# A change to a kernel

A Trainium2 kernel in Tile for eight cores. Each change is traced through the code before it is run; then its result is given, and at the end why.

## The inputs

From the reference program:

~~~python
D_MODEL = 4096
BATCH = 1
SEQ = 256
DEPTH = 1
CHUNK = 64
WINDOW = 128
WIN_CHUNKS = WINDOW // CHUNK
ATTN_HEAD_DIM = 128
ATTN_Q_HEADS = D_MODEL // 256
ATTN_KV_HEADS = ATTN_Q_HEADS // 4
ATTN_WIDTH = ATTN_Q_HEADS * ATTN_HEAD_DIM
KV_WIDTH = ATTN_KV_HEADS * ATTN_HEAD_DIM
HGRN_HEADS = D_MODEL // 256
HGRN_EXPAND = 128
HGRN_HEAD_V = 128
HGRN_WIDTH = HGRN_HEADS * HGRN_EXPAND
HGRN_V_WIDTH = HGRN_HEADS * HGRN_HEAD_V
SPLITS = (ATTN_WIDTH, KV_WIDTH, KV_WIDTH, ATTN_WIDTH,
          HGRN_WIDTH, HGRN_WIDTH, HGRN_V_WIDTH, HGRN_V_WIDTH,
          D_MODEL, D_MODEL)
N_IN = int(sum(SPLITS))
SPLIT_POINTS = tuple(int(p) for p in np.cumsum(SPLITS)[:-1])
EPS = 1e-6
kernel_name = "hybrid_swa_sink_hgrn2_gated_merge"
_drawn_inputs = setup_float32
def setup_float32(seed: int = 0) -> dict:
    key = jax.random.key(0)
    ks = jax.random.split(key, 10)
    f32 = jnp.float32
    x = jax.random.normal(ks[0], (BATCH, SEQ, D_MODEL), f32)
    norm_gain = 1.0 + 0.02 * jax.random.normal(ks[1], (DEPTH, D_MODEL), f32)
    w_in = jax.random.normal(ks[2], (DEPTH, D_MODEL, N_IN), f32) * D_MODEL ** -0.5
    attn_sinks = 0.5 * jax.random.normal(ks[3], (DEPTH, ATTN_Q_HEADS), f32)
    lb_logits = jax.random.normal(ks[4], (DEPTH + 1, HGRN_WIDTH), f32)
    hgrn_norm_gain = 1.0 + 0.02 * jax.random.normal(ks[5], (DEPTH, HGRN_V_WIDTH), f32)
    w_up_attn = jax.random.normal(ks[6], (DEPTH, ATTN_WIDTH, D_MODEL), f32) * ATTN_WIDTH ** -0.5
    w_up_hgrn = jax.random.normal(ks[7], (DEPTH, HGRN_V_WIDTH, D_MODEL), f32) * HGRN_V_WIDTH ** -0.5
    w_out = jax.random.normal(ks[8], (DEPTH, D_MODEL, D_MODEL), f32) * D_MODEL ** -0.5
    final_norm_gain = 1.0 + 0.02 * jax.random.normal(ks[9], (D_MODEL,), f32)
    return {"x": x, "norm_gain": norm_gain, "w_in": w_in, "attn_sinks": attn_sinks,
            "lb_logits": lb_logits, "hgrn_norm_gain": hgrn_norm_gain,
            "w_up_attn": w_up_attn, "w_up_hgrn": w_up_hgrn, "w_out": w_out,
            "final_norm_gain": final_norm_gain}
def setup_float32(seed=0):
    import zlib
    import numpy as np
    out = dict(_drawn_inputs(seed))
    spreads = {}
    factors = {'norm_gain': 5.871, 'attn_sinks': 8.0, 'hgrn_norm_gain': 8.0, 'final_norm_gain': 2.81}
    for name, (base, spread) in spreads.items():
        noise = np.random.default_rng([zlib.crc32(name.encode()), seed]).standard_normal(out[name].shape)
        drawn = base * np.exp(spread * noise) if base else spread * noise
        out[name] = __import__('jax').numpy.asarray(drawn.astype(out[name].dtype))
    for name, factor in factors.items():
        out[name] = (out[name] * factor).astype(out[name].dtype)
    return out
def setup_inputs():
    return {k: jnp.asarray(v).astype(jnp.bfloat16) for k, v in setup_float32(0).items()}
~~~

## The kernel

This version passes the check below.

~~~python
import numpy as np
import concourse.bass as bass
from concourse import mybir
from concourse.masks import make_identity
from concourse.libnrt import PhysicalAddress, get_dma_mask_from_physical, logical_to_physical_core_id
BF = mybir.dt.bfloat16
F32 = mybir.dt.float32
U8 = mybir.dt.uint8
ALU = mybir.AluOpType
ACT = mybir.ActivationFunctionType
AX = mybir.AxisListType
C8 = ("core_a", "core_b", "hbm")
EPS = 1e-6
SCALE = 128 ** -0.5
LEVELS = [64, 32, 16, 8, 4, 2, 1]
def input_shard_spec():
    return {
        "x": (None, None, C8),
        "norm_gain": (None, C8),
        "w_out": (None, None, C8),
        "final_norm_gain": (C8,),
        "attn_sinks": (None, C8),
        "lb_logits": (None, C8),
        "hgrn_norm_gain": (None, C8),
        "w_up_attn": (None, None, C8),
        "w_up_hgrn": (None, None, C8),
    }
def _level_masks():
    s = np.arange(128)[:, None]
    t = np.arange(128)[None, :]
    m = np.zeros((128, len(LEVELS) + 2, 64), np.uint8)
    for i, h in enumerate(LEVELS):
        right = (np.arange(128) // h) % 2 == 1
        m[:, i] = ((s // (2 * h) == t // (2 * h)) & ((s // h) % 2 == 0))[:, right]
    m[:, len(LEVELS):] = np.eye(128, dtype=np.uint8).reshape(128, 2, 64)
    return m
def kernel(tc, ins, outs):
    nc = tc.nc
    ET = mybir.EngineType
    SP, VE, SE, TE, PL = ET.SP, ET.DVE, ET.Activation, ET.PE, ET.Pool
    V, S, P, PE, SY = nc.vector, nc.scalar, nc.gpsimd, nc.tensor, nc.sync
    x = ins["x"][0]
    w_in = ins["w_in"][0]
    out = outs[0][0]
    pidv = V.partition_id()
    masks_d = nc.inline_tensor(_level_masks(), name="masks_d")
    G8 = [list(range(8))]
    with (
        tc.sbuf_pool(name="cst", bufs=1) as c,
        tc.sbuf_pool(name="strm", bufs=6) as strm,
        tc.sbuf_pool(name="tmp", bufs=2) as tmp,
        tc.psum_pool(name="pj", bufs=3) as pj,
        tc.psum_pool(name="sm", bufs=3) as smp,
        tc.psum_pool(name="po", bufs=2) as po,
    ):
        ev_kv = c.tile([128, 8, 256], BF, name="ev_kv")
        ev_a = c.tile([128, 8, 512], BF, tag="ev_a", name="ev_a")
        ev_b = c.tile([128, 8, 512], BF, tag="ev_b", name="ev_b")
        ev_y = [c.tile([128, 8, 256], BF, name=f"ev_y{j}") for j in range(4)]
        ev_o = [c.tile([128, 8, n + 2], BF, name=f"ev_o{t}") for t, n in enumerate((512, 262, 262))]
        ev_xa = c.tile([128, 2, 8, 256], BF, tag="ev_xa", name="ev_xa")
        ev_xb = c.tile([128, 8 * 514], BF, tag="ev_xb", name="ev_xb")
        ev_x = [ev_xa[:, 0], ev_xa[:, 1], ev_xb[:, 0:2048].rearrange("p (r n) -> p r n", r=8), ev_xb[:, 2048:4112].rearrange("p (r n) -> p r n", r=8)]
        shared = [ev_xa[:], ev_xb[:]] + [ev_kv[:], ev_a[:], ev_b[:]] + [e[:] for e in ev_y] + [e[:] for e in ev_o]
        ones_b = c.tile([128, 128], BF, name="ones_b")
        V.memset(ones_b[:], 1.0)
        prm = c.tile([4, 128], BF, name="prm")
        prm2 = c.tile([6, 128], BF, name="prm2")
        identb = c.tile([128, 128], BF, name="identb")
        xr = c.tile([128, 2, 512], BF, name="xr")
        xv = x.rearrange("(t p) d -> p t d", p=128)
        make_identity(nc, identb[:])
        wf = [strm.tile([128, 16, 256], BF, tag="w", name=f"wf{i}") for i in range(2)]
        wq = [strm.tile([128, 16, 256], BF, tag="w", name=f"wqb{i}") for i in range(2)]
        wi = [strm.tile([128, 16, 256], BF, tag="w", name=f"wi{i}") for i in range(2)]
        w_in_j = w_in.rearrange("(r j p) n -> j p r n", j=4, p=128)
        def hload(eng, pid, w, col, j, rs=((0, 4), (4, 8))):
            for r, re in rs:
                k = 8 * (j % 2)
                eng.dma_start(out=w[j // 2][:, k + r:k + re, :], in_=w_in_j[j][:, r:re, bass.ds(pid * 256 + col, 256)])
        def xt(k):
            return ev_x[k % 4][:, k // 4, 0:256]
        xres = c.tile([128, 2, 256], BF, name="xres")
        def wload_in(col, ncols, k0, nk, name, parts=1):
            t = strm.tile([128, nk, ncols], BF, tag="w", name=name)
            n = nk // parts
            for i in range(parts):
                k1 = k0 + n * i
                SY.dma_start(out=t[:, n * i:n * i + n, :], in_=w_in[128 * k1:128 * (k1 + n), bass.ds(col, ncols)].rearrange("(k p) n -> p k n", p=128))
            return t
        ones_f = c.tile([128, 128], F32, name="ones_f")
        P.memset(ones_f[:], 1.0)
        epsc = c.tile([128, 2], F32, name="epsc")
        P.memset(epsc[:, 0:1], EPS)
        P.memset(epsc[:, 1:2], 128 * EPS)
        warm = c.tile([128, 2], F32, name="warm")
        S.activation(warm[:], epsc[:], ACT.Sqrt)
        AT = c.tile([128, 4, 128], BF, name="AT")
        P.memset(AT[:], 0.0)
        vmix = c.tile([128, 2, 128], BF, name="vmix")
        P.memset(vmix[:], 0.0)
        masks = c.tile([128, len(LEVELS) + 2, 64], U8, name="masks")
        sinkb = c.tile([128, 2], BF, name="sinkb")
        gainT = c.tile([128, 4], F32, name="gainT")
        mine = [c.tile([128, 258 if j == 3 else 256], BF, name=f"mine{j}") for j in range(4)]
        fps = [po.tile([128, 256], F32, tag="o", name=f"fps{h}") for h in range(2)]
        qps = [pj.tile([128, 256], F32, tag="p", name=f"qps{h}") for h in range(2)]
        def load_gain():
            prm_ps = smp.tile([128, 4], BF, tag="s", name="prm_ps")
            PE.transpose(prm_ps[:], prm[:], identb[0:4, 0:4])
            V.tensor_copy(gainT[:], prm_ps[:])
        prmT = c.tile([128, 6], F32, name="prmT")
        def load_prm2():
            prm2_ps = smp.tile([128, 6], BF, tag="s", name="prm2_ps")
            PE.transpose(prm2_ps[:], prm2[:], identb[0:6, 0:6])
            V.tensor_copy(prmT[:], prm2_ps[:])
        RB = c.tile([128, 256], F32, name="RB")
        RBh = c.tile([128, 256], F32, name="RBh")
        def make_rb():
            rb_ps = smp.tile([128, 256], F32, tag="s", name="rb_ps")
            for i in range(2):
                PE.matmul(rb_ps[:], ones_b[:], dg[:, i, :, :].rearrange("p t n -> p (t n)"), start=i == 0, stop=i == 1)
            V.tensor_scalar(RBh[:], rb_ps[:], 0.5, None, ALU.mult)
            V.tensor_copy(RB[:], rb_ps[:])
        def proj_w(w0, w1, col, hooks={}):
            ps = pj.tile([128, 256], F32, tag="p", name="pj_ps")
            for k in range(32):
                if k in hooks:
                    hooks[k]()
                wt, kk = (w0, k) if w1 is None else ((w0, k) if k < 16 else (w1, k - 16))
                PE.matmul(ps[:], wt[:, kk, col:col + 128], xt(k), start=k == 0, stop=k == 31)
            return ps
        def wpair(col, name, parts=1):
            return [wload_in(col, 256, 0, 16, name + "0", parts), wload_in(col, 256, 16, 16, name + "1", parts)]
        with tc.collective(replica_groups=G8, shared_outs=shared, sems=16) as cc:
            def bcast(dst, src, i):
                n = cc.remote_dma_broadcast_einops(dst, src, remote_sem=cc.sems[i], repeat="R p f -> S p R f")
                cc.wait_inc(cc.sems[i], n, acquire=[dst])
            fg = tmp.tile([128, 2, 256], F32, tag="f2", name="fg", bufs=4)
            kb = c.tile([128, 2, 256], BF, name="kb")
            def f_evac():
                make_rb()
                ft = tmp.tile([128, 2, 256], F32, tag="f2", name="ft", bufs=4)
                for h in range(2):
                    V.tensor_tensor(ft[:, h, :], fps[h][:], RBh[:], ALU.mult)
                    S.activation(ft[:, h, :], ft[:, h, :], ACT.Tanh)
                    V.tensor_scalar(fg[:, h, :], ft[:, h, :], lc1[:, h:h + 1], lc2[:, h:h + 1], ALU.mult, ALU.add)
                    V.tensor_scalar(kb[:, h, :], fg[:, h, :], -1.0, 1.0, ALU.mult, ALU.add)
            def silu_evac(ps, z, r, h):
                V.tensor_tensor(z[:, h, :], ps[:], RBh[:], ALU.mult)
                th = tmp.tile([128, 256], F32, tag="th", name="th")
                S.activation(th[:], z[:, h, :], ACT.Tanh)
                V.scalar_tensor_tensor(r[:, h, :], th[:], 1.0, z[:, h, :], ALU.add, ALU.mult)
            def silu(col, name, dt, parts=1, hooks=({}, {})):
                w = wpair(col, "w" + name, parts)
                r = c.tile([128, 2, 256], dt, name="r" + name)
                z = tmp.tile([128, 2, 256], F32, tag="f2", name="z" + name, bufs=4)
                for h in range(2):
                    silu_evac(proj_w(w[0], w[1], 128 * h, hooks[h]), z, r, h)
                return r
            def x_piece(j):
                V.tensor_scalar(mine[j][:, 0:256], x_ps[j > 0][:, j, :], gainT[:, j:j + 1], None, ALU.mult)
                bcast(ev_x[j], mine[j][:], 12 + j)
            def head_mm(w, pss, j):
                for r4 in (0, 4):
                    for h in range(2):
                        for r in range(r4, r4 + 4):
                            PE.matmul(pss[h][:], w[j // 2][:, 8 * (j % 2) + r, 128 * h:128 * h + 128], ev_x[j][:, r, 0:256], start=j == 0 and r == 0, stop=j == 3 and r == 7)
            def wi_mm(j):
                for r4 in (0, 4):
                    for t in range(2):
                        for r in range(r4, r4 + 4):
                            PE.matmul(vps[t][:], ev_x[j][:, r, 128 * t:128 * t + 128], wi[j // 2][:, 8 * (j % 2) + r, :], start=j == 0 and r == 0, stop=j == 3 and r == 7)
            warm_ps = pj.tile([128, 128], F32, tag="p", name="warm_ps")
            def warm_up(n):
                for i in range(n):
                    PE.matmul(warm_ps[:], ones_b[:], ones_b[:], start=True, stop=True)
            with tc.manual_schedule(engines={TE, VE, SE, SP}):
                SY.dma_start(out=xr[:, :, 0:128], in_=xv[:, :, 0:128])
                SY.dma_start(out=prm[:], in_=ins["norm_gain"][0].rearrange("(k p) -> k p", p=128))
                SY.dma_start(out=xr[:, :, 128:512], in_=xv[:, :, 128:512])
                pida = S.partition_id()
                hload(S, pida, wf, 7168, 0)
                pid = SY.partition_id()
                S.dma_start(out=prm2[0:4, :], in_=ins["lb_logits"][:, :].rearrange("l (h p) -> (l h) p", p=128))
                S.dma_start(out=prm2[4:6, :], in_=ins["hgrn_norm_gain"][0].rearrange("(h p) -> h p", p=128))
                warm_up(18)
                load_gain()
                x_ps = [smp.tile([128, 4, 256], BF, tag="s", name=f"x_ps{i}") for i in range(2)]
                for j in range(4):
                    if j == 1:
                        warm_up(6)
                    for t in range(2):
                        PE.transpose(x_ps[j > 0][:, j, 128 * t:128 * t + 128], xr[:, t, 128 * j:128 * j + 128], identb[:])
                x_piece(0)
                with nc.allow_low_precision(reason="the sum is kept in fp32 and rounded once when it is written"):
                    for t in range(2):
                        jk = tmp.tile([128, 512], BF, tag="jk", name="jk", bufs=1)
                        S.activation(jk[:], xr[:, t, :], ACT.Square, accum_out=mine[3][:, 256 + t:257 + t])
                V.tensor_copy(wq[0][:, 0, 0:1], mine[0][:, 0:1])
                hload(SY, pid, wq, 5120, 0)
                V.tensor_copy(wf[0][:, 8, 0:1], mine[0][:, 0:1])
                hload(SY, pid, wf, 7168, 1, ((0, 4),))
                hload(SY, pid, wi, 9216, 0)
                warm_up(24)
                vps = [pj.tile([128, 256], F32, tag="p", name="vps0"), smp.tile([128, 256], F32, tag="s", name="vps1")]
                for j in range(4):
                    if j < 3:
                        V.tensor_copy(wf[(j + 1) // 2][:, 8 * ((j + 1) % 2) + 4, 0:1], ev_x[j][:, 0, 0:1])
                        x_piece(j + 1)
                        hload(SY, pid, wf, 7168, j + 1, ((4, 8),))
                        hload(SY, pid, wq, 5120, j + 1)
                        hload(SY, pid, wi, 9216, j + 1)
                        if j < 2:
                            hload(SY, pid, wf, 7168, j + 2, ((0, 4),))
                    if j == 1:
                        SY.dma_start(out=masks[:], in_=masks_d[:, :, :])
                        SY.dma_start(out=sinkb[:], in_=ins["attn_sinks"][:, :].to_broadcast([128, 2]))
                    if j == 2:
                        load_prm2()
                    head_mm(wf, fps, j)
                    if j < 3:
                        head_mm(wq, qps, j)
                        wi_mm(j)
                ss = c.tile([128, 2], F32, name="ss")
                V.tensor_reduce(ss[:], ev_x[3][:, :, 256:258].rearrange("p r t -> p t r"), AX.X, ALU.add)
                rs = c.tile([128, 2], F32, name="rs")
                S.activation(rs[:], ss[:], ACT.Sqrt, bias=epsc[:, 0:1], scale=1.0 / 4096)
                V.reciprocal(rs[:], rs[:])
                dg = c.tile([128, 2, 2, 128], BF, name="dg")
                for t in range(2):
                    V.tensor_scalar(dg[:, 0, t, :], identb[:], rs[:, t:t + 1], None, ALU.mult)
                    V.scalar_tensor_tensor(dg[:, 1, t, :], identb[:], rs[:, t:t + 1], dg[:, 0, t, :], ALU.mult, ALU.subtract)
                hg = c.tile([128, 2], F32, name="hg")
                V.tensor_scalar(hg[:], prmT[:, 4:6], 128.0 ** 0.5, None, ALU.mult)
                lb = c.tile([128, 2], F32, name="lb")
                V.tensor_tensor(lb[:], prmT[:, 2:4], prmT[:, 0:2], ALU.subtract)
                S.activation(lb[:], lb[:], ACT.Exp)
                V.tensor_scalar(lb[:], lb[:], 1.0, None, ALU.add)
                V.reciprocal(lb[:], lb[:])
                V.tensor_scalar(lb[:], lb[:], 2.0 ** -63, None, ALU.max)
                lc1 = c.tile([128, 2], F32, name="lc1")
                V.tensor_scalar(lc1[:], lb[:], -0.5, 0.5, ALU.mult, ALU.add)
                lc2 = c.tile([128, 2], F32, name="lc2")
                V.tensor_tensor(lc2[:], lb[:], lc1[:], ALU.add)
            with tc.manual_schedule(engines={TE, SP}):
                f_evac()
                head_mm(wq, qps, 3)
                wi_mm(3)
                qb = c.tile([128, 2, 256], BF, name="rqb")
                zq = tmp.tile([128, 2, 256], F32, tag="f2", name="zqb", bufs=4)
                for h in range(2):
                    silu_evac(qps[h], zq, qb, h)
                gl = tmp.tile([128, 2, 256], F32, tag="f2", name="gl", bufs=4)
                S.activation(gl[:], fg[:], ACT.Ln)
                Gc = c.tile([128, 2, 256], F32, name="Gc")
                for h in range(2):
                    V.tensor_tensor_scan(Gc[:, h, :], ones_f[:, 0:1].to_broadcast([128, 256]), gl[:, h, :], 0.0, ALU.mult, ALU.add)
                Vh = c.tile([128, 2, 256], BF, name="Vh")
                for t in range(2):
                    V.tensor_scalar(Vh[:, t, :], vps[t][:], rs[:, t:t + 1], None, ALU.mult)
                Gf = Gc[:].rearrange("p h t -> p (h t)")
                kf_ = kb[:].rearrange("p h t -> p (h t)")
                qf_ = qb[:].rearrange("p h t -> p (h t)")
                AXc = c.tile([128, 2, 128], BF, name="AXc")
                osq = c.tile([128, 2, 256], BF, name="osq")
                oun = c.tile([128, 2, 256], F32, name="oun")
                def level(li):
                    h = ([128] + LEVELS + [0])[li]
                    if h:
                        nb = 512 // (2 * h)
                        Gv = Gf.rearrange("p (b u) -> p b u", u=2 * h)
                        D = tmp.tile([128, nb, 2 * h], F32, tag="D", name="D")
                        V.tensor_tensor(D[:], Gv, Gv[:, :, h - 1:h].to_broadcast([128, nb, 2 * h]), ALU.subtract)
                        E = tmp.tile([128, nb, 2 * h], BF, tag="E", name="E")
                        S.activation(E[:, :, h:], D[:, :, h:], ACT.Exp)
                        S.activation(E[:, :, :h], D[:, :, :h], ACT.Exp, scale=-1.0)
                        T = tmp.tile([128, nb, 2 * h], BF, tag="T", name="T", bufs=3)
                        V.tensor_tensor(T[:, :, h:], E[:, :, h:], qf_.rearrange("p (b u) -> p b u", u=2 * h)[:, :, h:], ALU.mult)
                        V.tensor_tensor(T[:, :, :h], E[:, :, :h], kf_.rearrange("p (b u) -> p b u", u=2 * h)[:, :, :h], ALU.mult)
                        L = R = T[:].rearrange("p b u -> p (b u)")
                    else:
                        L, R = kf_, qf_
                    if h == 128:
                        aps = smp.tile([128, 2, 128], F32, tag="s", name="ax_ps")
                        for hd in range(2):
                            PE.matmul(aps[:, hd, :], L[:, 256 * hd:256 * hd + 128], R[:, 256 * hd + 128:256 * hd + 256], start=True, stop=True)
                        V.tensor_copy(AXc[:], aps[:])
                    elif h:
                        nbi = 64 // h
                        aps = smp.tile([128, 4, nbi, h], F32, tag="s", name="al_ps")
                        for i in range(4):
                            PE.matmul(aps[:, i], L[:, 128 * i:128 * i + 128], T[:, nbi * i:nbi * i + nbi, h:], start=True, stop=True)
                        mk = masks[:, li - 1, :].rearrange("p (b u) -> p b u", u=h).unsqueeze(1).to_broadcast([128, 4, nbi, h])
                        V.copy_predicated(AT[:].rearrange("p i (b u) -> p i b u", u=2 * h)[:, :, :, h:], mk, aps[:])
                    else:
                        aps = smp.tile([128, 4, 128], F32, tag="s", name="al_ps")
                        for i in range(4):
                            PE.matmul(aps[:, i, :], L[:, 128 * i:128 * i + 128], R[:, 128 * i:128 * i + 128], start=True, stop=True)
                        mk = masks[:, len(LEVELS):, :].rearrange("p a b -> p (a b)").unsqueeze(1).to_broadcast([128, 4, 128])
                        V.copy_predicated(AT[:], mk, aps[:])
                def h_out():
                    o_ps = smp.tile([128, 2, 256], F32, tag="s", name="o_ps")
                    for hd in range(2):
                        hs = slice(128 * hd, 128 * hd + 128)
                        PE.matmul(o_ps[:, hd, 0:128], Vh[:, 0, hs], AT[:, 2 * hd, :], start=True, stop=True)
                        PE.matmul(o_ps[:, hd, 128:256], Vh[:, 1, hs], AT[:, 2 * hd + 1, :], start=True, stop=False)
                        PE.matmul(o_ps[:, hd, 128:256], Vh[:, 0, hs], AXc[:, hd, :], start=False, stop=True)
                    S.activation(osq[:], o_ps[:], ACT.Square)
                    V.tensor_copy(oun[:], o_ps[:])
                def h_norm():
                    n_ps = smp.tile([128, 512], F32, tag="s", name="n_ps")
                    PE.matmul(n_ps[:], ones_b[:], osq[:].rearrange("p h t -> p (h t)"), start=True, stop=True)
                    rn = tmp.tile([128, 2, 256], F32, tag="f2", name="rn", bufs=4)
                    S.activation(rn[:].rearrange("p h t -> p (h t)"), n_ps[:], ACT.Ln, bias=epsc[:, 1:2])
                    S.activation(rn[:], rn[:], ACT.Exp, scale=-0.5)
                    V.tensor_tensor(oun[:], oun[:], rn[:], ALU.mult)
                w = wpair(pid * 256, "wq", 4)
                qa = c.tile([128, 2, 256], BF, name="qa")
                for h in range(2):
                    ps = proj_w(w[0], w[1], 128 * h, ({}, {8: lambda: level(0), 19: lambda: level(1), 30: lambda: level(2)})[h])
                    V.tensor_tensor(qa[:, h, :], ps[:], RB[:], ALU.mult)
                wkv = wload_in(pid % 2 * 512 + pid // 2 * 128 + 2048, 128, 0, 32, "wkv", 2)
                kvm = c.tile([128, 256], BF, name="kvm")
                ps = proj_w(wkv, None, 0, {9: lambda: level(3), 20: lambda: level(4), 31: lambda: level(5)})
                V.tensor_tensor(kvm[:], ps[:], RB[:], ALU.mult)
                bcast(ev_kv[:], kvm[:], 0)
                vt = c.tile([128, 2, 128], BF, name="vt")
                prb = c.tile([128, 4, 128], BF, name="prb")
                pT = c.tile([128, 4, 128], BF, name="pT")
                oa = c.tile([128, 2, 256], F32, name="oa")
                def att1():
                    kv = c.tile([128, 2, 256], BF, name="kv")
                    V.tensor_copy(kv[:], ev_kv[:, bass.ds(pidv // 2 * 2, 2), :])
                    v_ps = smp.tile([128, 2, 128], BF, tag="s", name="v_ps")
                    for t in range(2):
                        PE.transpose(v_ps[:, t, :], kv[:, 1, 128 * t:128 * t + 128], identb[:])
                    V.tensor_copy(vt[:], v_ps[:])
                    V.tensor_copy(vmix[0:64, :, :], v_ps[0:64, :, :])
                    V.tensor_copy(vmix[64:128, 1, :], v_ps[64:128, 0, :])
                    s_ps = smp.tile([128, 4, 128], F32, tag="s", name="s_ps")
                    for hd in range(2):
                        for t in range(2):
                            PE.matmul(s_ps[:, 2 * hd + t, :], qa[:, hd, 128 * t:128 * t + 128], kv[:, 0, 128 * t:128 * t + 128], start=True, stop=True)
                    for hd in range(2):
                        PE.matmul(s_ps[0:64, 2 * hd + 1, 64:128], qa[:, hd, 128:192], kv[:, 0, 64:128], start=True, stop=True)
                    for hd in range(2):
                        V.memset(s_ps[0:64, 2 * hd, 64:128], -1e30)
                    mx = c.tile([128, 4], F32, name="mx")
                    V.tensor_reduce(mx[:], s_ps[:], AX.X, ALU.max)
                    sk = sinkb[:].unsqueeze(2).to_broadcast([128, 2, 2])
                    nm = c.tile([128, 4], F32, name="nm")
                    V.scalar_tensor_tensor(nm[:].rearrange("p (h t) -> p h t", h=2), mx[:].rearrange("p (h t) -> p h t", h=2), SCALE, sk, ALU.mult, ALU.max)
                    V.tensor_scalar(nm[:], nm[:], -1.0, None, ALU.mult)
                    pr = tmp.tile([128, 4, 128], F32, tag="f2", name="pr", bufs=4)
                    den = c.tile([128, 4], F32, name="den")
                    for i in range(4):
                        S.activation(pr[:, i, :], s_ps[:, i, :], ACT.Exp, bias=nm[:, i:i + 1], scale=SCALE, accum_out=den[:, i:i + 1])
                    es = c.tile([128, 4], F32, name="es")
                    V.tensor_tensor(es[:].rearrange("p (h t) -> p h t", h=2), sk, nm[:].rearrange("p (h t) -> p h t", h=2), ALU.add)
                    S.activation(es[:], es[:], ACT.Exp)
                    V.tensor_tensor(den[:], den[:], es[:], ALU.add)
                    V.reciprocal(den[:], den[:])
                    V.tensor_tensor(prb[:], pr[:], den[:].unsqueeze(2).to_broadcast([128, 4, 128]), ALU.mult)
                def att2():
                    pT_ps = smp.tile([128, 4, 128], BF, tag="s", name="pT_ps")
                    for i in range(4):
                        PE.transpose(pT_ps[:, i, :], prb[:, i, :], identb[:])
                    V.tensor_copy(pT[:], pT_ps[:])
                def att3():
                    oa_ps = smp.tile([128, 2, 256], F32, tag="s", name="oa_ps")
                    for hd in range(2):
                        for t in range(2):
                            PE.matmul(oa_ps[:, hd, 128 * t:128 * t + 64], vmix[:, t, :], pT[:, 2 * hd + t, 0:64], start=True, stop=True)
                            PE.matmul(oa_ps[:, hd, 128 * t + 64:128 * t + 128], vt[:, t, :], pT[:, 2 * hd + t, 64:128], start=True, stop=True)
                    V.tensor_copy(oa[:], oa_ps[:])
                za = silu(pid * 256 + 3072, "za", F32, 1, ({10: lambda: level(6), 21: lambda: level(7)}, {0: lambda: level(8), 14: h_out}))
                zb = silu(pid * 256 + 11264, "zb", F32, 1, ({4: h_norm}, {}))
                aT = c.tile([128, 512], BF, name="aT")
                def attn_done():
                    att3()
                    V.tensor_tensor(aT[:].rearrange("p (h t) -> p h t", h=2), oa[:], za[:], ALU.mult)
                    bcast(ev_a[:], aT[:], 1)
                bT = c.tile([128, 512], BF, name="bT")
                for hd in range(2):
                    V.scalar_tensor_tensor(bT[:, 256 * hd:256 * hd + 256], zb[:, hd, :], hg[:, hd:hd + 1], oun[:, hd, :], ALU.mult, ALU.mult)
                bcast(ev_b[:], bT[:], 2)
                tg = [c.tile([128, 4, 256], F32, name=f"tg{i}") for i in range(2)]
                for i, base in enumerate((13312, 17408)):
                    for q in range(2):
                        w = wpair(pid * 512 + (base + 256 * q), f"wg{i}{q}")
                        for h in range(2):
                            ps = proj_w(w[0], w[1], 128 * h, {(0, 0): {4: att1}, (0, 1): {20: att2}, (1, 0): {8: attn_done}}.get((q, h), {}) if i == 0 else {})
                            V.tensor_tensor(tg[i][:, 2 * q + h, :], ps[:], RBh[:], ALU.mult)
                            S.activation(tg[i][:, 2 * q + h, :], tg[i][:, 2 * q + h, :], ACT.Tanh)
            if True:
                fgain = c.tile([128, 2, 256], BF, name="fgain")
                V.tensor_copy(fgain[:, 0, 0:1], tg[0][:, 1, 0:1])
                V.tensor_copy(xres[:, 0, 0:1], tg[0][:, 1, 0:1])
                SY.dma_start(out=fgain[:], in_=ins["final_norm_gain"][:].rearrange("(o h n) -> o h n", o=1, h=2).to_broadcast([128, 2, 256]))
                SY.dma_start(out=xres[:], in_=xv[:, 0, :].rearrange("p (h n) -> p h n", h=2))
                xr2 = c.tile([128, 2, 256], BF, name="xr2")
                V.tensor_copy(xr2[:, 0, 0:1], tg[0][:, 1, 0:1])
                fgh = c.tile([128, 256], BF, name="fgh")
                for h in range(2):
                    SY.dma_start(out=xr2[64 * h:64 * h + 64, :, :], in_=x[128:256, 256 * h:256 * h + 256].rearrange("(i t) n -> t i n", i=2))
                    V.tensor_scalar(fgh[64 * h:64 * h + 64, :], fgain[64 * h:64 * h + 64, h, :], 0.5, None, ALU.mult)
                V.tensor_scalar(xr2[:], xr2[:], 2.0, None, ALU.mult)
                pair = c.tile([128, 128], BF, name="pair")
                for h in range(2):
                    V.tensor_tensor(pair[:, 64 * h:64 * h + 64], identb[:, 0:64], identb[:, 64:128], ALU.add)
                wup = []
                wua = c.tile([128, 2, 8, 512], BF, tag="xr", name="wua")
                for q in range(2):
                    V.tensor_copy(wua[:, q, 0, 0:1], bT[:, 0:1])
                for i, nme in enumerate(("w_up_attn", "w_up_hgrn")):
                    for q in range(2):
                        t = wua[:, q] if i == 0 else strm.tile([128, 8, 512], BF, tag="w", name=f"wup{i}{q}")
                        SY.dma_start(out=t if i == 0 else t[:], in_=ins[nme][0][1024 * q:1024 * q + 1024, :].rearrange("(k p) n -> p k n", p=128))
                        wup.append(t)
                wo = []
                wov = ins["w_out"][0].rearrange("(r j p) n -> j p r n", j=4, p=128)
                for j in range(4):
                    t = c.tile([128, 8, 512], BF, tag="ev_x" + "ab"[j - 2], name=f"wo{j}") if j >= 2 else strm.tile([128, 8, 512], BF, tag="w", name=f"wo{j}")
                    if j < 3:
                        SY.dma_start(out=t[:], in_=wov[j])
                    wo.append(t)
            for j in range(4):
                pab = []
                for i, ev in enumerate((ev_a, ev_b)):
                    ps = pj.tile([128, 256], F32, tag="p", name="up_ps")
                    for k in range(16):
                        PE.matmul(ps[:], wup[2 * i + k // 8][:, k % 8, 128 * j:128 * j + 128], ev[:, k // 2, 256 * (k % 2):256 * (k % 2) + 256], start=k == 0, stop=k == 15)
                    pab.append(ps)
                t1 = tmp.tile([128, 256], F32, tag="t1", name="t1")
                V.scalar_tensor_tensor(t1[:], tg[0][:, j, :], 1.0, pab[0][:], ALU.add, ALU.mult)
                t2 = tmp.tile([128, 256], F32, tag="t2", name="t2")
                V.scalar_tensor_tensor(t2[:], tg[1][:, j, :], 1.0, pab[1][:], ALU.add, ALU.mult)
                ym = c.tile([128, 256], BF, name=f"ym{j}")
                V.tensor_tensor(ym[:], t1[:], t2[:], ALU.add)
                bcast(ev_y[j][:], ym[:], 3 + j)
                if j == 1:
                    V.tensor_copy(wo[3][:, 0, 0:1], ym[:, 0:1])
                    SY.dma_start(out=wo[3][:], in_=wov[3])
            S.activation(warm[:], tg[1][:, 3, 0:2], ACT.Sqrt, bias=epsc[:, 0:1], scale=0.0)
            def to_rank0(*sends):
                for arm in tc.SwitchCoreId([PL]):
                    me = arm.logical % 8
                    first = arm.logical - me
                    phys = [logical_to_physical_core_id(first + r, arm.node_id_4) for r in range(8)]
                    routes = [get_dma_mask_from_physical(p, phys[0]) for p in phys]
                    root = PhysicalAddress.from_phys(phys[0], node_id=arm.node_id_4)
                    for dst, i, c0, c1 in sends:
                        if me:
                            P.memset(dst[:, 1:, c0:c1], 0.0)
                    for dst, i, c0, c1 in sends:
                        if me:
                            cc.remote_dma(dst[:, me, c0:c1], dst[:, 0, c0:c1], remote_sem=cc.sems[i], pid=root.pnc, routing_id=root.rid, dma_engine_mask=routes[me])
                        else:
                            cc.wait_inc(cc.sems[i], sum(bin(m).count("1") for m in routes[1:]), acquire=[dst[:, 1:, c0:c1]])
            for t in (1, 2):
                P.memset(ev_o[t][:, 0, 0:4], 0.0)
                P.memset(ev_o[t][:, 0, 260:264], 0.0)
            st = c.tile([128, 3], F32, name="st")
            ops = {}
            def out_part(i, c0, cn, js):
                if i not in ops:
                    ops[i] = po.tile([128, cn], F32, tag="o", name=f"out_ps{i}")
                for j in js:
                    for r in range(8):
                        PE.matmul(ops[i][:], ev_y[j][:, r, 0:128], wo[j][:, r, c0:c0 + cn], start=j == 0 and r == 0, stop=j == 3 and r == 7)
            def out_full(i):
                c0 = 256 * i
                xn = c.tile([128, 256], F32, name=f"xn{i}")
                V.scalar_tensor_tensor(xn[:], ops[i][:], 0.5, xres[:, i, :], ALU.mult, ALU.add)
                jk = tmp.tile([128, 256], BF, tag="jk", name="jk3", bufs=1)
                with nc.allow_low_precision(reason="the sum is kept in fp32 and rounded once when it is written"):
                    S.activation(jk[:], xn[:], ACT.Square, accum_out=ev_o[0][:, 0, 512 + i:513 + i])
                V.tensor_tensor(ev_o[0][:, 0, c0:c0 + 256], xn[:], fgain[:, i, :], ALU.mult)
                to_rank0((ev_o[0], 7 + i, c0, c0 + 256 + 2 * i))
            def out_half(i, t, c0, cn):
                ps = po.tile([128, cn], F32, tag="o", name=f"out_ps{i}")
                fused = i == 4
                if fused:
                    for h in range(2):
                        PE.matmul(ps[64 * h:64 * h + 64, :], identb[:, 64 * h:64 * h + 64], xr2[:, t - 1, c0:c0 + cn], start=True, stop=False)
                for j in range(4):
                    for r in range(8):
                        for h in range(2):
                            PE.matmul(ps[64 * h:64 * h + 64, :], ev_y[j][:, r, 64 + 64 * t:128 + 64 * t], wo[j][:, r, 256 * h + c0:256 * h + c0 + cn], start=not fused and j == 0 and r == 0, stop=j == 3 and r == 7)
                src = ps
                if not fused:
                    src = c.tile([128, cn], F32, name=f"xn{i}")
                    V.tensor_tensor(src[:], ps[:], xr2[:, t - 1, c0:c0 + cn], ALU.add)
                q = 260 if c0 else 3
                jk = tmp.tile([128, cn], BF, tag="jk", name="jk3", bufs=1)
                with nc.allow_low_precision(reason="the sum is kept in fp32 and rounded once when it is written"):
                    S.activation(jk[:], src[:], ACT.Square, scale=0.5, accum_out=ev_o[t][:, 0, q:q + 1])
                V.tensor_tensor(ev_o[t][:, 0, 4 + c0:4 + c0 + cn], src[:], fgh[:, c0:c0 + cn], ALU.mult)
                return ev_o[t], 7 + i, 4 + c0 if c0 else 0, 264 if c0 else 4 + cn
            def rstd(t, src):
                S.activation(st[:, t:t + 1], src, ACT.Sqrt, bias=epsc[:, 0:1], scale=1.0 / 4096)
                V.reciprocal(st[:, t:t + 1], st[:, t:t + 1])
            def finish0():
                V.tensor_reduce(st[:, 0:1], ev_o[0][:, :, 512:514], AX.XY, ALU.add)
                rstd(0, st[:, 0:1])
                ob = c.tile([128, 2, 8, 256], BF, tag="ev_a", name="ob0")
                for h in range(2):
                    V.tensor_scalar(ob[:, h, :, :], ev_o[0][:, :, 256 * h:256 * h + 256], st[:, 0:1], None, ALU.mult)
                    (S if h else SY).dma_start(out=out[0:128, :].rearrange("p (r h n) -> h p r n", r=8, h=2)[h], in_=ob[:, h, :, :])
            tots = {}
            def total(t, q, start, stop):
                if start:
                    tots[t] = smp.tile([128, 1], F32, tag="s", name=f"tot{t}")
                for r in range(8):
                    PE.matmul(tots[t][:], pair[:], ev_o[t][:, r, q:q + 1], start=start and r == 0, stop=stop and r == 7)
            def finish(t):
                rstd(t, tots[t][:])
                ob = c.tile([128, 8, 256], BF, tag=f"tg{t - 1}", name=f"ob{t}")
                dst = out[64 + 64 * t:128 + 64 * t, :].rearrange("t (r h n) -> h t r n", r=8, h=2)
                V.tensor_scalar(ob[:], ev_o[t][:, :, 4:260], st[:, t:t + 1], None, ALU.mult)
                for h in range(2):
                    (S if h and t == 2 else SY).dma_start(out=dst[h], in_=ob[64 * h:64 * h + 64])
            with tc.manual_schedule(engines={TE, VE, SE, SP}):
                out_part(0, 0, 256, (0, 1, 2))
                out_part(1, 256, 256, (0,))
                out_part(0, 0, 256, (3,))
                out_full(0)
                out_part(1, 256, 256, (1, 2, 3))
                out_full(1)
                finish0()
                to_rank0(out_half(2, 1, 0, 256))
                to_rank0(out_half(3, 2, 0, 192), out_half(4, 2, 192, 64))
                total(1, 3, True, True)
                finish(1)
                landed = c.tile([128, 8], BF, name="landed")
                V.tensor_copy(landed[:], ev_o[2][:, :, 100])
                V.tensor_copy(landed[:], ev_o[2][:, :, 220])
                total(2, 3, True, False)
                total(2, 260, False, True)
                finish(2)
~~~

## The check

Each version is built for the chip and then run in the instruction-level simulator with its race detector on. The run must end, and the outputs must be finite and agree with the reference within bounds. A version can fail by a data race, a semaphore race, a deadlock, NaN or inf, wrong values, a read of memory that it has not written, or a refusal by the build. The simulator fills memory that was never written with NaN and refuses most reads of bytes that still belong to an earlier tile. Tile gives a tile its slot at its first write; tiles of one tag take their slots in the order in which the code first writes them, while other ready work may be reordered; a deadlock over slots is found when the kernel is built.

## Change 1, to the kernel above

~~~diff
--- before.py
+++ after.py
@@ -213,9 +213,6 @@
                         hload(SY, pid, wi, 9216, j + 1)
                         if j < 2:
                             hload(SY, pid, wf, 7168, j + 2, ((0, 4),))
-                    if j == 1:
-                        SY.dma_start(out=masks[:], in_=masks_d[:, :, :])
-                        SY.dma_start(out=sinkb[:], in_=ins["attn_sinks"][:, :].to_broadcast([128, 2]))
                     if j == 2:
                         load_prm2()
                     head_mm(wf, fps, j)
@@ -316,6 +313,8 @@
                     S.activation(rn[:], rn[:], ACT.Exp, scale=-0.5)
                     V.tensor_tensor(oun[:], oun[:], rn[:], ALU.mult)
                 w = wpair(pid * 256, "wq", 4)
+                SY.dma_start(out=masks[:], in_=masks_d[:, :, :])
+                SY.dma_start(out=sinkb[:], in_=ins["attn_sinks"][:, :].to_broadcast([128, 2]))
                 qa = c.tile([128, 2, 256], BF, name="qa")
                 for h in range(2):
                     ps = proj_w(w[0], w[1], 128 * h, ({}, {8: lambda: level(0), 19: lambda: level(1), 30: lambda: level(2)})[h])
@@ -374,7 +373,7 @@
                             PE.matmul(oa_ps[:, hd, 128 * t:128 * t + 64], vmix[:, t, :], pT[:, 2 * hd + t, 0:64], start=True, stop=True)
                             PE.matmul(oa_ps[:, hd, 128 * t + 64:128 * t + 128], vt[:, t, :], pT[:, 2 * hd + t, 64:128], start=True, stop=True)
                     V.tensor_copy(oa[:], oa_ps[:])
-                za = silu(pid * 256 + 3072, "za", F32, 1, ({10: lambda: level(6), 21: lambda: level(7)}, {0: lambda: level(8), 14: h_out}))
+                za = silu(pid * 256 + 3072, "za", F32, 2, ({10: lambda: level(6), 21: lambda: level(7)}, {0: lambda: level(8), 14: h_out}))
                 zb = silu(pid * 256 + 11264, "zb", F32, 1, ({4: h_norm}, {}))
                 aT = c.tile([128, 512], BF, name="aT")
                 def attn_done():
@@ -439,7 +438,7 @@
                 ym = c.tile([128, 256], BF, name=f"ym{j}")
                 V.tensor_tensor(ym[:], t1[:], t2[:], ALU.add)
                 bcast(ev_y[j][:], ym[:], 3 + j)
-                if j == 1:
+                if j == 2:
                     V.tensor_copy(wo[3][:, 0, 0:1], ym[:, 0:1])
                     SY.dma_start(out=wo[3][:], in_=wov[3])
             S.activation(warm[:], tg[1][:, 3, 0:2], ACT.Sqrt, bias=epsc[:, 0:1], scale=0.0)
~~~

### Trace

1. The diff, hunk by hunk.
 - Hunk 1 removes the SP loads of `masks` and `sinkb` from trip j == 1 of the head loop (first manual block, SP manual).
 - Hunk 2 puts the same two loads after `w = wpair(pid * 256, "wq", 4)` in the second block (TE and SP manual).
 - Hunk 3 changes `parts` for `za` from 1 to 2: tag "w" tiles, 16 by 256.
 - Hunk 4 moves the seed copy into `wo[3]` and its load from j == 1 to j == 2; `wo[3]` has tag "ev_xb", bufs 1.

2. Readers of `masks`. `level(li)` reads it in `V.copy_predicated(...)` for li ≥ 1. Calls start at hook 19 of the second `proj_w` of "wq" (level(1)); level(0) has h = 128 and takes the `AXc` branch with no mask. The loads are now traced after `wpair` and before the `for h` loop, so the write precedes every read in trace order and Tile draws the read-after-write wait. `sinkb` is read in `att1` through `sk`, a hook of the `wg00` projection, later still. Neither tile shares a tag, so both keep their own slot. Nothing is read unwritten.

3. Does SP order create a cycle? SP is manual here, so the queue is: four parts of wq0, four parts of wq1, masks, sinkb, then wkv, and so on. The wq tiles need two slots of "w" (bufs=6). The six first tiles are wf0, wf1, wqb0, wqb1, wi0, wi1 in allocation; first writes go by `hload` and the seed copies. The wq0 tile takes the slot of an early tile, freed after `head_mm(wf, fps, 3)`; the second takes another wf slot or a wqb slot. Those readers, `head_mm(wf, fps, 3)`, `head_mm(wq, qps, 3)` and `wi_mm(3)`, stand on PE before the "wq" projection and wait on no masks. So masks waits in SP only behind loads whose release lies earlier on PE; level(1) on PE at hook 19 needs T from Vector and the PSUM "s" slots, and copy_predicated waits for the mask DMA. That DMA follows loads that the same projection already needs. No cycle.

4. Does level(1) delay PSUM slots into a cycle? "s" has three banks; al_ps is released by copy_predicated, which waits only for masks. Masks depends on nothing later on PE. It closes.

5. `za` with parts=2: n = 16 // 2 = 8; i = 0 writes `t[:, 0:8, :]` from k1 = k0, i = 1 writes `t[:, 8:16, :]` from k1 = k0 + 8. For k0 = 16 the rows are 2048:3072 and 3072:4096. Shapes [128, 8, 256] agree on both sides. Two writes into one tile at disjoint ranges; the matmuls for kk 0..15 wait on whichever part covers them.

6. The `wo[3]` move. `wo[3]` is `c.tile(... tag="ev_xb")`, 8*512 = 4096 elements against ev_xb's 4112, bufs 1. Its first write is the Vector seed at j == 2, after `ym` of j == 2. It must wait for the last access to `ev_xb`: `xt(k)` reads for k % 4 in (2, 3), ending in the wg11 projection. All these are traced before. `wo[2]` uses tag "ev_xa" and its DMA is unmoved, so no first-write order within a tag changes: ev_xb has just two tiles.

7. Are other queues affected by the late load? The region at `for j in range(4)` is outside any manual block, so SP there is scheduled by Tile. The seed copy reads `ym[:, 0:1]` of j == 2, written by the tensor_tensor just above. The DMA overwrites the seeded bytes, write after write, which Tile orders. The remaining trip j == 3 never touches `wo[3]`. First reader: `out_part(0, 0, 256, (3,))` in the last block, traced after, and that too is ordered behind the DMA.

8. Does `ev_xb` being in `shared` matter? It is a remote broadcast target: ev_x[2] and ev_x[3] get remote data. A peer's broadcast into it must have landed before wo[3] overwrites; the local `wait_inc(..., acquire=[dst])` on sems 14 and 15 precedes the local reads, and all eight senders are counted in it. A later write only widens that margin. No remote write into ev_xb comes after.

9. Could the final manual block precede the wo[3] DMA on SP? SP there starts with `finish0`'s store, which needs ops from wo[3]. The load is traced before the block, and the block's own order pins only its own instructions. `ob0` reuses "ev_a", whose last reader is the j == 3 up projection; it is unaffected by the move. No cycle appears.

10. Forecast. Changes alter when loads are issued, not what they carry. The riskiest new access is copy_predicated's read of `masks` in level(1), closed by the DMA traced before the `for h` loop. A pass is expected.

Verdict before the run: it passes the check (chance of passing: 93 in 100).

### Result

The version passed the check.

## Why change 1 passed

A near version read memory that it had not written, or went out of bounds:

~~~text
concourse.bass_interp.WorkerFailure: Worker process crashed during simulation: 1 (exit code 1), 2 (exit code 1), 3 (exit code 1), 4 (exit code 1), 5 (exit code 1), 6 (exit code 1), 7 (exit code 1), 8 (exit code 1)
Worker 1 raised RuntimeError: Attempt to read data for sbuf tensor masks_154 (id: 35) accessed memory that's uninitialized
(The other workers' errors are in this exception's `raised`, and on stderr.)
~~~

From that version to this one:

~~~diff
--- before.py
+++ after.py
@@ -314,4 +314,6 @@
                     V.tensor_tensor(oun[:], oun[:], rn[:], ALU.mult)
                 w = wpair(pid * 256, "wq", 4)
+                SY.dma_start(out=masks[:], in_=masks_d[:, :, :])
+                SY.dma_start(out=sinkb[:], in_=ins["attn_sinks"][:, :].to_broadcast([128, 2]))
                 qa = c.tile([128, 2, 256], BF, name="qa")
                 for h in range(2):
@@ -319,6 +321,4 @@
                     V.tensor_tensor(qa[:, h, :], ps[:], RB[:], ALU.mult)
                 wkv = wload_in(pid % 2 * 512 + pid // 2 * 128 + 2048, 128, 0, 32, "wkv", 2)
-                SY.dma_start(out=masks[:], in_=masks_d[:, :, :])
-                SY.dma_start(out=sinkb[:], in_=ins["attn_sinks"][:, :].to_broadcast([128, 2]))
                 kvm = c.tile([128, 256], BF, name="kvm")
                 ps = proj_w(wkv, None, 0, {9: lambda: level(3), 20: lambda: level(4), 31: lambda: level(5)})
~~~

The move of the `masks` load could most easily have broken the kernel, because `level(li)` with li of 1 to 8 reads `masks` in `V.copy_predicated`, and the first such call comes early. `level(0)` has h = 128 and only fills `AXc`. `level(1)` is hook 19 of the h = 1 `proj_w` of `wq`, and `level(2)` is hook 30 of the same call. Here `SY.dma_start(out=masks[:], in_=masks_d[:, :, :])` stands after `wpair(pid * 256, "wq", 4)` and before the `for h in range(2)` loop, so the write is traced before every read and each reader waits for the DMA.

In the near version the same line stood after `wkv`, below that loop. `level(1)` and `level(2)` were then traced with no earlier write of `masks`. A read can depend only on writes already traced, so at best the later DMA waited for the reads. The simulator reported `masks_154` as uninitialized; the message names no instruction, and the reader is likely the `copy_predicated` of `level(1)`. The deciding rule comes from the order of the code and from the message. `sinkb` had no such risk: `att1` is traced far later.

The `wo[3]` move and the two-part `za` load keep their coverage: rows 0 to 4096 in pieces of 1024, and the first reader is in the last block.

On a chip. No chip run of this version is shown, and a pass in the simulator leaves that open.

The trace in hindsight. The forecast was right. Step 2 decided it: it finds the first reader at hook 19 of the second `wq` projection and the load traced before the loop. The near run supports that cause.

Step 3 is false where it says the wq0 tile takes a slot "freed after `head_mm(wf, fps, 3)`". `w[j // 2]` is index 0 for j of 0 and 1, so `wf0`, `wqb0` and `wi0` are last read in trip j == 1, by `head_mm(wf, fps, 1)`, `head_mm(wq, qps, 1)` and `wi_mm(1)`. Only the index-1 tiles last until j == 3. Its finding of no cycle stands. Step 4 is false where it says that `copy_predicated` "waits only for masks": it also reads `aps`, so it waits for the matmuls of its own `level(li)` call on PE as well. These are traced before it and do not read `masks`, so its conclusion stands too. The pass settles the doubts over the slots and the `wo[3]` move. No step rested on a left-out line.

To carry over. When a load of a constant tile is moved later, list the first call that reads it, hooks run inside an earlier projection included, and check that the load is traced before that call.
